# A change to a kernel

A Trainium2 kernel in Tile. Each change is traced through the code before it is run; then its result is given, and at the end why.

## The inputs

From the reference program:

~~~python
D_MODEL = 1024
BATCH = 1
SEQ = 1024
DEPTH = 1
CHUNK = 64
MIX_WIDTH = D_MODEL
POOL_WIDTH = D_MODEL // 2
POOL_GROUPS = 4
POOL_GROUP_DIM = POOL_WIDTH // POOL_GROUPS
POOL_WINDOWS = (2, 4, 8, 16)
GDN_WIDTH = MIX_WIDTH - POOL_WIDTH
GDN_HEADS = 4
GDN_HEAD_DIM = GDN_WIDTH // GDN_HEADS
CONV_WIDTH = 4
D_FF = 4 * D_MODEL
EPS = 1e-6
IN_WIDTH = POOL_WIDTH + 4 * GDN_WIDTH + 2 * GDN_HEADS
kernel_name = "hybrid_pool_gdn_trunk"
_drawn_inputs = setup_inputs
def setup_inputs(seed: int = 0) -> dict:
    key = jax.random.key(seed)
    ks = jax.random.split(key, 16)
    nrm = jax.random.normal
    H, Dh = GDN_HEADS, GDN_HEAD_DIM
    x = nrm(ks[0], (BATCH, SEQ, D_MODEL), jnp.float32)
    norm_mix = 1.0 + 0.02 * nrm(ks[1], (DEPTH, D_MODEL), jnp.float32)
    w_in = nrm(ks[2], (DEPTH, D_MODEL, IN_WIDTH), jnp.float32) * D_MODEL ** -0.5
    conv_w = nrm(ks[3], (DEPTH, CONV_WIDTH, 3 * GDN_WIDTH), jnp.float32) * CONV_WIDTH ** -0.5
    w_pool = nrm(ks[4], (DEPTH, POOL_GROUPS, POOL_GROUP_DIM, POOL_GROUP_DIM), jnp.float32) * POOL_GROUP_DIM ** -0.5
    pool_scale = 1.0 + 0.1 * nrm(ks[5], (DEPTH, POOL_WIDTH), jnp.float32)
    a_log = jnp.log(jax.random.uniform(ks[6], (DEPTH, H), jnp.float32, 1.0, 16.0))
    dt = jnp.exp(jax.random.uniform(ks[7], (DEPTH, H), jnp.float32, math.log(1e-3), math.log(1e-1)))
    dt_bias = dt + jnp.log(-jnp.expm1(-dt))
    gdn_norm = 1.0 + 0.02 * nrm(ks[8], (DEPTH, Dh), jnp.float32)
    w_out = nrm(ks[9], (DEPTH, MIX_WIDTH, D_MODEL), jnp.float32) * MIX_WIDTH ** -0.5
    norm_mlp = 1.0 + 0.02 * nrm(ks[10], (DEPTH, D_MODEL), jnp.float32)
    w_up = nrm(ks[11], (DEPTH, D_MODEL, D_FF), jnp.float32) * D_MODEL ** -0.5
    w_down = nrm(ks[12], (DEPTH, D_FF, D_MODEL), jnp.float32) * D_FF ** -0.5
    norm_final = 1.0 + 0.02 * nrm(ks[13], (D_MODEL,), jnp.float32)
    return {"x": x, "norm_mix": norm_mix, "w_in": w_in, "conv_w": conv_w, "w_pool": w_pool,
            "pool_scale": pool_scale, "a_log": a_log, "dt_bias": dt_bias, "gdn_norm": gdn_norm,
            "w_out": w_out, "norm_mlp": norm_mlp, "w_up": w_up, "w_down": w_down,
            "norm_final": norm_final}
def setup_inputs(seed=0):
    import zlib
    import numpy as np
    out = dict(_drawn_inputs(seed))
    spreads = {}
    factors = {'norm_mix': 3.284,
     'gdn_norm': 20.044,
     'norm_mlp': 11.431,
     'norm_final': 20.313,
     'pool_scale': 2.874}
    for name, (base, spread) in spreads.items():
        noise = np.random.default_rng([zlib.crc32(name.encode()), seed]).standard_normal(out[name].shape)
        drawn = base * np.exp(spread * noise) if base else spread * noise
        out[name] = __import__('jax').numpy.asarray(drawn.astype(out[name].dtype))
    for name, factor in factors.items():
        out[name] = (out[name] * factor).astype(out[name].dtype)
    return out
~~~

## The kernel

This version passes the check below. Parts that the changes do not touch are left out, as marked.

~~~python
from contextlib import ExitStack
import concourse.bass as bass
import concourse.tile as tile
from concourse import mybir
from concourse._compat import with_exitstack
F32 = mybir.dt.float32
F32R = mybir.dt.float32r
F16 = mybir.dt.float16
AF = mybir.ActivationFunctionType
ALU = mybir.AluOpType
PSUM = bass.MemoryType.PSUM
P = 128
D = 1024
S = 1024
FF = 4096
KT = D // P
NT = S // P
NH = 4
HALF = 512
CH = HALF // P
EPS = 1e-6
@with_exitstack
def hybrid_trunk(ctx, tc, x, norm_mix, w_in, conv_w, w_pool, pool_scale, a_log, dt_bias,
                 gdn_norm, w_out, norm_mlp, w_up, w_down, norm_final, out):
    nc = tc.nc
    V, A, G, T = nc.vector, nc.scalar, nc.gpsimd, nc.tensor
    class Clocked:
        now = 0.0
        def matmul(self, out, lhsT, rhs, start, stop, goes_on=False):
            n = 1
            for d in rhs.shape[1:]:
                n *= d
            rate = {F16: n, F32R: n if n >= 256 else 4 * n}.get(rhs.dtype, 4 * max(n, P))
            self.now += rate / 2400
            T0.matmul(out, lhsT, rhs, start=start, stop=stop, skip_group_check=goes_on)
        def transpose(self, out, in_, identity):
            self.now += 2 * P / 2400
            T0.transpose(out, in_, identity)
# ... lines 39 to 42 left out
    def opened(**kw):
        c = tc.tile_pool(**kw)
        return c, c.__enter__()
    def close(c):
        c.__exit__(None, None, None)
    const = ctx.enter_context(tc.tile_pool(name="const", bufs=1))
    ws = ctx.enter_context(tc.tile_pool(name="ws", bufs=2))
    big = ctx.enter_context(tc.tile_pool(name="big", bufs=9))
    psa = ctx.enter_context(tc.tile_pool(name="psa", bufs=2, space=PSUM))
    def acc_bank():
        return psa.tile([P, HALF], F32, name="acc", tag="acc")
    def big_tile(nm, shape, dt=F32):
        return big.tile([P] + shape, dt, name=nm, tag="big")
    xin = {}
    def load_x(i):
        xin[i] = []
        for j in range(2):
            t = big_tile("xin", [2, D])
            for e in range(2):
                r0 = (CH * i + 2 * j + e) * P
                nc.sync.dma_start(out=t[:, e, :], in_=x2[r0:r0 + P, :])
            xin[i].append(t)
    ident = const.tile([P, P], F32, name="ident")
    G.memset(ident, 1.0)
    G.affine_select(ident, ident, pattern=[[-1, P]], compare_op=ALU.is_equal, fill=0.0, base=0, channel_multiplier=1)
    mhalf = const.tile([P, 4], F32, name="mhalf")
# ... lines 69 to 71 left out
    upc, upp = opened(name="up", bufs=1)
    cvc, cvp = opened(name="cv", bufs=2, side="right")
    def turned(nm, *srcs):
        n = sum(src.shape[0] for src in srcs)
        rows = cvp.tile([n, P], F32, name=f"r{nm}", tag="cy")
        r0 = 0
        for src in srcs:
            nc.sync.dma_start(out=rows[r0:r0 + src.shape[0]], in_=src)
            r0 += src.shape[0]
        return rows, const.tile([P, n], F32, name=nm)
    def turn_rows(rows, cols):
        n = cols.shape[-1]
        pc = work_bank()
        T.transpose(pc[:, :n], rows, ident[:n, :n])
        A.copy(cols, pc[:, :n])
    def work_bank():
        return psg.tile([P, HALF], F32, name="bank", tag="bank")
# ... lines 89 to 94 left out
    def split_w(src, shape, eng, hp=None, ht="wh", lt="wl", bufs=5, rp=None, rbufs=3):
        raw = (rp or ws).tile(shape, F32, name="raw", tag="raw", bufs=rbufs)
        last["load"] = nc.sync.dma_start(out=raw, in_=src)
        hp = hp or ws
        hi = hp.tile(shape, F32R, name=ht, tag=ht, bufs=bufs)
        lo = hp.tile(shape, F32R, name=lt, tag=lt, bufs=bufs)
        A.copy(hi, raw)
        eng.tensor_tensor(lo, raw, hi.bitcast(F32), op=ALU.subtract)
        return hi, lo
    def mm3(acc, wh, wl, mh, ml, first, last, goes_on=False):
        T.matmul(acc, wh, mh, first, False, goes_on)
        T.matmul(acc, wh, ml, False, False, goes_on)
        T.matmul(acc, wl, mh, False, last, goes_on)
    def mm3_steps(acc, wh, wl, mh, ml, first, last):
        T.matmul(acc, wh, mh, start=first, stop=False)
        yield
        T.matmul(acc, wh, ml, start=False, stop=False)
        yield
        T.matmul(acc, wl, mh, start=False, stop=last)
        yield
    def rsqrt(s):
        n = s.shape[-1]
        last["rsqrt"] = G.tensor_tensor(s, s, mhalf[:, :n], op=ALU.pow)
    def rms_rstd(src, junk, st):
        A.activation(junk, src, AF.Square, accum_out=st)
        V.tensor_scalar(st, st, 1.0 / D, EPS, op0=ALU.mult, op1=ALU.add)
        rsqrt(st)
    def rms_tokens(src, xn):
        st = ws.tile([P, 1], F32, name="st", tag="st", bufs=4)
        rms_rstd(src, xn, st)
        V.tensor_scalar(xn, src, st, None, op0=ALU.mult)
    def turn(xs, k, pt, js=range(4)):
        for j in js:
            T.transpose(pt[:, j * P:(j + 1) * P], xs[j][:, k * P:(k + 1) * P], ident)
    def weigh(pt, k, hi, lo, nw):
        A.activation(hi, pt, AF.Copy, scale=nw[:, k:k + 1])
        last["lo"] = V.scalar_tensor_tensor(lo, pt, nw[:, k:k + 1], hi, op0=ALU.mult, op1=ALU.subtract)
    def u_part(i, q):
        return [upp.tile([P, 4, HALF], F32R, name=f"u{m}{i}", tag=f"u{m}", bufs=2) for m in "hl"]
    def norm_u(i):
        xs = []
        for j in range(2):
            xn = big_tile("xn", [2, D])
            for e in range(2):
                rms_tokens(xin[i][j][:, e, :], xn[:, e, :])
                xs.append(xn[:, e, :])
        return xs
# ... lines 142 to 144 left out
    for j in range(4):
        if j == 3:
            T.transpose(banks[7][:, 3 * P:3 * P + KT], nmix_rows, ident[:KT, :KT])
            A.copy(nmix, banks[7][:, 3 * P:3 * P + KT])
        for k in range(KT):
            turn(xs, k, banks[k], [j])
# ... lines 151 to 157 left out
    wdp = ctx.enter_context(tc.tile_pool(name="wd", bufs=1, space=bass.MemoryType.DRAM))
    in_parts = {}
    def keep_parts(nm, pairs):
        kept = []
        for b, parts in enumerate(pairs):
            to = [wdp.tile(m.shape, F32, name=f"{nm}{b}{e}") for m, e in zip(parts, "hl")]
            for d, m in zip(to, parts):
                nc.sync.dma_start(out=d, in_=m.bitcast(F32))
            kept.append(to)
        return kept
    def load_parts(kept, pool=None):
        parts = []
        for m, tag in zip(kept, ("wh", "wl")):
            t = (pool or ws).tile(m.shape, F32R, name=tag, tag=tag, bufs=5)
            nc.sync.dma_start(out=t.bitcast(F32), in_=m)
            parts.append(t)
        return parts
    def in_weights(col, eng):
        if col in in_parts:
            return [load_parts(kept) for kept in in_parts[col]]
        wt = [split_w(wv[:, 2 * b:2 * b + 2, col:col + 256], [P, 2, 256], eng) for b in range(4)]
        in_parts[col] = keep_parts(f"wd{col}_", wt)
        return wt
# ... lines 181 to 187 left out
    pscale, gnorm, nmlp = cols[:, 48:52], const.tile([P, 1], F32, name="gnorm"), cols[:, 53:61]
    alog_b = const.tile([P, NH], F32, name="alog_b")
    dtb_b = const.tile([P, NH], F32, name="dtb_b")
    nc.sync.dma_start(out=alog_b, in_=a_log.broadcast_to([P, NH]))
    nc.sync.dma_start(out=dtb_b, in_=dt_bias.broadcast_to([P, NH]))
    wab_r = gp.tile([P, KT, 8], F32, name="wab_r")
    nc.sync.dma_start(out=wab_r, in_=w_in2[:, 2560:2568].rearrange("(k p) c -> p k c", p=P))
    wab = gp.tile([P, KT, 16], F32R, name="wab")
# ... lines 196 to 199 left out
    low_t = cvp.tile([P, P], F32, name="low_t", tag="cy")
    G.memset(low_t, 1.0)
    G.affine_select(low_t, low_t, pattern=[[-1, P]], compare_op=ALU.is_gt, fill=0.0, base=0, channel_multiplier=1)
    u_r = gp.tile([P, P], F32R, name="u_r")
    V.tensor_copy(u_r, low_t)
    ones_f = cvp.tile([P, P], F32, name="ones_f", tag="cy")
    G.memset(ones_f, 1.0)
    ones_r = gp.tile([P, P], F32R, name="ones_r")
    V.tensor_copy(ones_r, ones_f)
    ones_c = gp.tile([P, 1], F32, name="ones_c")
    G.memset(ones_c, 1.0)
    ident_h = gp.tile([P, P], F16, name="ident_h")
    V.tensor_copy(ident_h, ident)
    upto = gp.tile([P, P], F32, name="upto")
    V.tensor_tensor(upto, ones_f, low_t, op=ALU.subtract)
    upto_r = gp.tile([P, P], F32R, name="upto_r")
    V.tensor_copy(upto_r, upto)
    lev = []
    for l in range(7):
        b = 1 << l
        m = gp.tile([P, P], F16, name=f"lev{l}")
# ... lines 221 to 226 left out
        G.affine_select(m3, m3, pattern=[[-2 * b, nb], [0, 2 * b]], compare_op=ALU.is_ge, fill=0.0, base=-o,
                        channel_multiplier=1)
        G.affine_select(m3, m3, pattern=[[2 * b, nb], [0, 2 * b]], compare_op=ALU.is_gt, fill=0.0, base=o + b,
                        channel_multiplier=-1)
        G.affine_select(m, m, pattern=[[-1, P]], compare_op=ALU.not_equal, fill=1.0, base=0, channel_multiplier=1)
        lev.append(m)
    cnt_i = gp.tile([P, 16], mybir.dt.int32, name="cnt_i")
    G.iota(cnt_i, pattern=[[1, 16]], base=1, channel_multiplier=0)
    rcnt = gp.tile([P, 16], F32, name="rcnt")
    V.tensor_copy(rcnt, cnt_i)
    V.reciprocal(rcnt, rcnt)
    chalo = gp.tile([P, 12, 3], F32, name="chalo")
    phalo = gp.tile([P, NH, 16], F32, name="phalo")
    ready.close()
    flags, strands = {}, []
    def done(name, after=0.0):
        flags[name] = T.now + after
    def start(g):
        strands.append([g, T.now])
# ... lines 246 to 248 left out
                if st[1] not in flags:
                    continue
                st[1] = flags[st[1]]
            if st[1] <= T.now:
                try:
                    r = next(st[0])
                    st[1] = r if isinstance(r, str) else T.now + r
                except StopIteration:
                    strands.remove(st)
                return True
        return False
    def run(dense):
        for r in dense:
            until = T.now + (r if isinstance(r, float) else 0.0)
            while T.now < until or isinstance(r, str) and not flags.get(r, T.now + 1) <= T.now:
                if not advance():
                    T.now += 0.1
            while advance():
                pass
    def finish():
        while strands:
            if not advance():
                T.now += 0.1
    sm = [P, CH, NH]
    def gates(i, hi, lo, res):
        def small(nm, dt=F32, keep=False):
            return gp.tile(sm, dt, name=f"{nm}{i}" if keep else nm, tag=f"{nm}{i}" if keep else nm)
        pa = work_bank()
        for k in range(KT):
            T.matmul(pa[:16], wab[:, k, :], hi[k], start=(k == 0), stop=False)
            T.matmul(pa[:16], wab[:, k, :], lo[k], start=False, stop=(k == KT - 1))
        abT = cvp.tile([16, HALF], F32, name="abT", tag="cy")
        A.copy(abT, pa[:16])
        yield 3.0
        pa = work_bank()
        for c in range(CH):
            T.transpose(pa[:, c * 16:(c + 1) * 16], abT[:, c * P:(c + 1) * P], ident[:16, :16])
        ab2 = gp.tile([P, CH, 16], F32, name="ab2", tag="ab2")
        A.copy(ab2, pa[:, :CH * 16].rearrange("p (c e) -> p c e", e=16))
        ab = gp.tile([P, CH, 8], F32, name="ab", tag="ab")
        V.tensor_tensor(ab, ab2[:, :, 0:8], ab2[:, :, 8:16], op=ALU.add)
        ga, gr, ge, gu, gs = small("ga"), small("gr"), small("ge"), small("gu"), small("gs")
        g_hi, g_lo = small("g_hi", F32R, True), small("g_lo", F32R, True)
        beta, kds, egl, eg, neg = (small(nm, keep=True) for nm in ("beta", "kds", "egl", "eg", "neg"))
        V.tensor_tensor(ga, ab[:, :, 0:4], dtb_b.unsqueeze(1).broadcast_to(sm), op=ALU.add)
        V.tensor_scalar(gs, ga, -1.0, None, op0=ALU.mult)
        V.tensor_tensor(gs, ga, gs, op=ALU.max)
        A.activation(ge, gs, AF.Exp, scale=-1.0)
        V.tensor_scalar(gu, ge, 1.0, None, op0=ALU.add)
        V.tensor_scalar(gs, gu, -1.0, None, op0=ALU.add)
        V.tensor_tensor(gs, ge, gs, op=ALU.subtract)
        V.reciprocal(gr, gu)
        V.tensor_tensor(gs, gs, gr, op=ALU.mult)
        A.activation(gu, gu, AF.Ln)
        V.tensor_tensor(gu, gu, gs, op=ALU.add)
        V.tensor_scalar(ga, ga, 0.0, None, op0=ALU.max)
        V.tensor_tensor(ga, ga, gu, op=ALU.add)
        V.tensor_tensor(ga, ga, alog_b.unsqueeze(1).broadcast_to(sm), op=ALU.mult)
        V.tensor_copy(g_hi, ga)
        V.tensor_tensor(g_lo, ga, g_hi, op=ALU.subtract)
        A.activation(ge, ab[:, :, 4:8], AF.Exp, scale=-1.0)
        V.tensor_scalar(ge, ge, 1.0, None, op0=ALU.add)
        V.reciprocal(beta, ge)
        yield 7.5
        pg = work_bank()
        n = CH * NH
        for o, w in ((0, u_r), (n, ones_r), (2 * n, upto_r)):
            for first, g in ((True, g_hi), (False, g_lo)):
                T.matmul(pg[:, o:o + n], w, g.rearrange("p c h -> p (c h)"), start=first, stop=not first)
        A.activation(kds, pg[:, 0:n].rearrange("p (c h) -> p c h", h=NH), AF.Exp)
        V.tensor_tensor(kds, kds, beta, op=ALU.mult)
        A.activation(egl, pg[:, n:2 * n].rearrange("p (c h) -> p c h", h=NH), AF.Exp)
        A.activation(eg, pg[:, 2 * n:3 * n].rearrange("p (c h) -> p c h", h=NH), AF.Exp)
        V.tensor_scalar(neg, eg, -1.0, None, op0=ALU.mult)
        res[i] = g_hi, g_lo, beta, kds, egl, eg, neg
        done(f"gates{i}", 1.5)
    def conv_silu(i, acc, t, dst):
        cr = cvp.tile([P, 3 + HALF], F32, name="cr", tag="cr")
        if i == 0:
            V.memset(cr[:, 0:3], 0.0)
        else:
            V.tensor_copy(cr[:, 0:3], chalo[:, t, :])
        with tc.high_priority(offset=60):
            A.copy(cr[:, 3:], acc)
        if i == 0:
            V.tensor_copy(chalo[:, t, :], cr[:, HALF:HALF + 3])
        cy = cvp.tile([P, HALF], F32, name="cy", tag="cy")
        tap = [cols[:, e * 12 + t:e * 12 + t + 1] for e in range(4)]
        with tc.high_priority(offset=60):
            A.activation(cy, acc, AF.Copy, scale=tap[3])
        for e in range(3):
            V.scalar_tensor_tensor(cy, cr[:, e:e + HALF], tap[e], cy, op0=ALU.mult, op1=ALU.add)
        A.activation(dst, cy, AF.Tanh, scale=0.5)
        V.scalar_tensor_tensor(dst, dst, 1.0, cy, op0=ALU.add, op1=ALU.mult)
    def pool_group(i, acc, g, dst):
        w = 2 << g
        W = 16 + HALF
        pr = cvp.tile([P, W], F32, name="pr", tag="cr")
        if i == 0:
            V.memset(pr[:, 0:16], 0.0)
        else:
            V.tensor_copy(pr[:, 0:16], phalo[:, g, :])
        with tc.high_priority(offset=60):
            last["pr"] = A.copy(pr[:, 16:], acc)
        if i == 0:
            V.tensor_copy(phalo[:, g, :], pr[:, HALF:HALF + 16])
        cur, n = pr, 1
        while n < w:
            nxt = cvp.tile([P, W], F32, name="nxt", tag="cy")
            V.tensor_copy(nxt[:, 0:n], cur[:, 0:n])
            V.tensor_tensor(nxt[:, n:], cur[:, n:], cur[:, :W - n], op=ALU.add)
            cur, n = nxt, 2 * n
        o = 16
        if i == 0:
            hd = gp.tile([P, 16], F32, name="hd", tag="gr")
            V.tensor_scalar(hd, rcnt, 1.0 / w, None, op0=ALU.max)
            V.tensor_tensor(hd, hd, cur[:, 16:32], op=ALU.mult)
            V.tensor_tensor(pr[:, 16:32], hd, pr[:, 16:32], op=ALU.subtract)
            o = 32
        V.scalar_tensor_tensor(pr[:, o:], cur[:, o:], 1.0 / w, pr[:, o:], op0=ALU.mult, op1=ALU.subtract)
        wr = cvp.tile([P, P], F32, name="wr", tag="wr", bufs=1)
        with tc.issue_after(last["pr"].ins):
            nc.sync.dma_start(out=wr, in_=w_pool[0, g])
        wgh = cvp.tile([P, P], F32R, name="wgh", tag="wgh", bufs=1)
        wgl = cvp.tile([P, P], F32R, name="wgl", tag="wgl", bufs=1)
        V.tensor_copy(wgh, wr)
        V.tensor_tensor(wgl, wr, wgh, op=ALU.subtract)
        ph = cvp.tile([P, HALF], F32R, name="ph", tag="ph", bufs=1)
        pl = cvp.tile([P, HALF], F32R, name="pl", tag="pl", bufs=1)
        A.copy(ph, pr[:, 16:])
        V.tensor_tensor(pl, pr[:, 16:], ph, op=ALU.subtract)
        yield 8.0 + g
        pp = work_bank()
        mm3(pp, wgh, wgl, ph, pl, True, True)
        A.activation(dst, pp, AF.Copy, scale=pscale[:, g:g + 1])
        done(f"p{i}{g}", 1.5)
    qT, kT, vT, zT, pT = {}, {}, {}, {}, {}
    COL = {"q": (512, qT), "k": (1024, kT), "v": (1536, vT), "z": (2048, zT), "p": (0, pT)}
    def project(i, what, eng, between=None):
        c0, dst = COL[what]
        hi, lo = u[i]
        dst[i] = big_tile(f"{what}T", [NH, HALF])
        for j in range(2):
            if j and between:
                yield from between()
            col = c0 + 256 * j
            wt = first_weights if i == 0 and what == "k" and j == 0 else in_weights(col, eng)
            acc = [acc_bank(), acc_bank()]
            for q in range(2):
                if i == 1 and what == "k" and j == 0:
                    yield f"u1{q}"
                for t in range(2):
                    for k in range(4 * q, 4 * q + 4):
                        wh, wl = (m[:, k % 2, t * P:(t + 1) * P] for m in wt[k // 2])
                        yield from mm3_steps(acc[t], wh, wl, hi[k], lo[k], k == 0, k == KT - 1)
                    if q == 0:
                        continue
                    h = 2 * j + t
                    d = dst[i][:, h, :]
                    if what == "p":
                        start(pool_group(i, acc[t], h, d))
                    elif what == "z":
                        with tc.high_priority(offset=60):
                            A.activation(d, acc[t], AF.Tanh, scale=0.5)
                            V.scalar_tensor_tensor(d, d, 1.0, acc[t], op0=ALU.add, op1=ALU.mult)
                    else:
                        conv_silu(i, acc[t], "qkv".index(what) * 4 + h, d)
                if i == 0 and what == "p" and j == 1:
                    done(f"u0{q}")
        done(f"{what}{i}", 6.0)
    SLACK = 2.0
    KHOP = 8.0
    gts = {}
    hs = [P, NH, P]
    def bc(m):
        return m.unsqueeze(1).broadcast_to(hs)
    def bcol(m):
        return m.unsqueeze(2).broadcast_to(hs)
    def flat(m):
        return m.rearrange("p h c -> p (h c)")
    def gt(nm, bufs=1, dt=F32, shape=hs, tag=None):
        return gp.tile(shape, dt, name=nm, tag=tag or nm, bufs=bufs)
    def bank():
        return work_bank().rearrange("p (h c) -> p h c", h=NH)
    def mm(acc, lhsT, rhs, start=True, stop=True):
        for h in range(NH):
            T.matmul(acc[:, h, :], lhsT[:, h, :], rhs[:, h, :], start=start, stop=stop)
    def tr(acc, src):
        for h in range(NH):
            T.transpose(acc[:, h, :], src[:, h, :], ident)
    def squares(src, acc):
        junk = gt("junk", dt=F16, shape=[P, P])
        for h in range(NH):
            A.activation(junk, src[:, h, :], AF.Square, accum_out=acc[:, h:h + 1])
    def of_half(m, c):
        return m[c // CH][:, :, (c % CH) * P:(c % CH + 1) * P]
    def prepare(c, r):
        g_hi, g_lo, beta, kds, egl, eg, neg = (m[:, c % CH, :] for m in gts[c // CH])
        rh, rl = gt("rh", dt=F32R), gt("rl", dt=F32R)
        for dst, gg in ((rh, g_hi), (rl, g_lo)):
            for h in range(NH):
                A.activation(dst[:, h, :], upto, AF.Copy, scale=gg[:, h:h + 1].bitcast(F32))
        yield 2.0 * SLACK
        pd, pk = bank(), bank()
        T.matmul(pd, u_r, flat(rh), start=True, stop=False)
        T.matmul(pd, u_r, flat(rl), start=False, stop=True)
        tr(pk, of_half(kT, c))
        dec = gt("dec")
        A.activation(dec, pd, AF.Exp)
        G.tensor_tensor(dec, dec, bc(upto), op=ALU.mult)
        ds = gt("ds", tag="rh")
        G.tensor_tensor(ds, dec, bc(ident), op=ALU.subtract)
        rk = gt("rk", 2, shape=[P, NH])
        squares(pk, rk)
        V.tensor_scalar(rk, rk, 4 * EPS, None, op0=ALU.add)
        rsqrt(rk)
        kn = gt("kn")
        V.tensor_tensor(kn, pk, bcol(rk), op=ALU.mult)
        yield KHOP
        pn = bank()
        tr(pn, kn)
        knT = gt("knT", 2)
        A.copy(knT, pn)
        kd = gt("kd", 2)
        G.tensor_tensor(kd, kn, bcol(kds), op=ALU.mult)
        yield 1.2 * SLACK
        pm = bank()
        mm(pm, knT, knT)
        m = gt("m")
        for h in range(NH):
            V.scalar_tensor_tensor(m[:, h, :], pm[:, h, :], beta[:, h:h + 1], ds[:, h, :], op0=ALU.mult, op1=ALU.mult)
        m1, m2 = gt("m1", 2, F16), gt("m2", 2, F16)
        V.tensor_copy(m1, m)
        G.tensor_tensor(m2, m, m1, op=ALU.subtract)
        V.tensor_tensor(m1, m1, bc(ident_h), op=ALU.add)
        r.update(m1=m1, m2=m2, kd=kd, egl=egl, beta=beta, knT=knT, dec=dec, eg=eg, neg=neg)
        done(f"prepared{c}", 2.5 * SLACK)
    def query(c, r):
        qc = of_half(qT, c)
        sq = gt("sq")
        A.activation(sq, qc, AF.Square)
        yield 1.0 * SLACK
        pa, ps = bank(), work_bank()
        mm(pa, r["knT"], qc)
        for h in range(NH):
            T.matmul(ps[:, h:h + 1], sq[:, h, :], ones_c, start=True, stop=True)
        at = gt("at", 2)
        for h in range(NH):
            V.scalar_tensor_tensor(at[:, h, :], pa[:, h, :], r["beta"][:, h:h + 1], r["dec"][:, h, :], op0=ALU.mult,
                                   op1=ALU.mult)
        qe = gt("qe", 3, shape=[P, NH])
        V.tensor_scalar(qe, ps[:, 0:NH], 4 * EPS, EPS * P, op0=ALU.add, op1=ALU.mult)
        r.update(qe=qe, at=at)
        done(f"queried{c}")
    def invert(c, r):
        m1 = r["m1"]
        t, tt = gt("t", 3, F16), gt("tt", 3, F16)
        V.tensor_tensor(tt, m1, bc(lev[0]), op=ALU.mult)
        yield 1.0 * SLACK
        pt = bank()
        for h in range(NH):
            T.matmul(pt[:, h, :], tt[:, h, :], ident_h, start=True, stop=True)
        A.copy(t, pt)
        yield 0.9 * SLACK
        for l in range(1, 7):
# ... lines 514 to 521 left out
            t, tt = gt("t", 3, F16), gt("tt", 3, F16)
            A.copy(t, pt)
            A.copy(tt, ptt)
            if l < 6:
                yield 1.0 * SLACK
        r.update(t=t, tt=tt)
        done(f"inverted{c}", 1.0 * SLACK)
    def correct(c, r):
# ... lines 530 to 535 left out
        V.tensor_tensor(ee, bc(ident), pe, op=ALU.subtract)
# ... lines 537 to 540 left out
        V.tensor_tensor(hh, p1, tt, op=ALU.add)
# ... lines 542 to 549 left out
        V.tensor_tensor(ti, p2, tt, op=ALU.add)
        v = gt("v")
        A.activation(v, pv, AF.Copy, scale=0.5)
        r.update(v=v, ti=ti)
        done(f"corrected{c}", 1.0 * SLACK)
    state = [None]
    def scan(c, r):
# ... lines 557 to 566 left out
        py = bank()
        mm(py, r["ti"], w)
        y = gt("y")
        A.copy(y, py)
        yield 1.0 * SLACK
        if c < NT - 1:
# ... lines 573 to 584 left out
        if old is not None:
            pq, on = bank(), gt("on", tag="w")
            mm(pq, of_half(qT, c), old)
            A.copy(on, po)
            for h in range(NH):
                V.scalar_tensor_tensor(on[:, h, :], pq[:, h, :], r["eg"][:, h:h + 1], on[:, h, :], op0=ALU.mult,
# ... lines 591 to 596 left out
        on = po if old is not None else gt("on", tag="w")
        V.tensor_tensor(on, po, bcol(so), op=ALU.mult)
# ... lines 599 to 601 left out
        tr(pt, on)
        A.activation(of_half(qT, c), pt, AF.Copy, scale=gnorm)
        done(f"o{c}", 1.5)
    made = [{} for _ in range(NT)]
    def prepares():
        for c in range(NT):
            if c % CH == 0:
                yield f"k{c // CH}"
                yield f"gates{c // CH}"
            if c:
                yield f"queried{c - 1}"
            if c > 1:
                yield f"scan{c - 2}"
            yield from prepare(c, made[c])
    def queries():
        for c in range(NT):
            yield f"prepared{c}"
            if c % CH == 0:
                yield f"q{c // CH}"
            yield from query(c, made[c])
    def inverts():
        for c in range(NT):
            yield f"prepared{c}"
            yield from invert(c, made[c])
    def corrects():
        for c in range(NT):
            yield f"inverted{c}"
            yield from correct(c, made[c])
    def scans():
        for c in range(NT):
            yield f"corrected{c}"
            yield f"queried{c}"
            yield from scan(c, made[c])
    def second_u(xs):
        for q in range(2):
            yield f"u0{q}"
            th, tl = u_part(1, q)
            for k in range(4):
                pt = work_bank()
                turn(xs, 4 * q + k, pt)
                weigh(pt, 4 * q + k, th[:, k, :], tl[:, k, :], nmix)
                u[1][0].append(th[:, k, :])
                u[1][1].append(tl[:, k, :])
                yield 0.5
            done(f"u1{q}", 1.0)
    wov = w_out2.rearrange("(k p) n -> p k n", p=P)
    ht, pools = [], {}
    def load_h(i):
        for j in range(2):
            t = big_tile("h", [2, D])
            for e in range(2):
                r0 = (CH * i + 2 * j + e) * P
                nc.sync.dma_start(out=t[:, e, :], in_=x2[r0:r0 + P, :])
            ht.extend([t[:, 0, :], t[:, 1, :]])
    def wout_weights(n, ks):
        return [split_w(wov[:, k, n * HALF:(n + 1) * HALF], [P, HALF], V,
                        *((pools["wo"], "woh", "wol", 4) if k >= 4 else ())) for k in ks]
    def gate_out(t):
        i, cs = t // CH, (t % CH) * P
        o = qT[i][:, :, cs:cs + P]
        G.tensor_tensor(o, o, zT[i][:, :, cs:cs + P], op=ALU.mult)
    def out_split(t):
        i, cs = t // CH, (t % CH) * P
        mh = pools["mo"].tile([P, KT, P], F32R, name="mh", tag="mh")
        ml = pools["mo"].tile([P, KT, P], F32R, name="ml", tag="ml")
        for o, src in ((0, pT), (4, qT)):
            A.copy(mh[:, o:o + 4, :], src[i][:, :, cs:cs + P])
            V.tensor_tensor(ml[:, o:o + 4, :], src[i][:, :, cs:cs + P], mh[:, o:o + 4, :], op=ALU.subtract)
        return mh, ml
    def out_proj(t, n, wt, bank, parts=None):
        mh, ml = parts or out_split(t)
        acc = bank()
        ks = list(wt if isinstance(wt, dict) else range(KT))
        for k in ks:
            wh, wl = wt[k]
            yield from mm3_steps(acc, mh[:, k, :], ml[:, k, :], wh, wl, k == ks[0], k == ks[-1])
        hsl = ht[t][:, n * HALF:(n + 1) * HALF]
        V.tensor_tensor(hsl, acc, hsl, op=ALU.add)
    def out_proj2(t, n, wt, parts):
        accs = [acc_bank(), acc_bank()]
        q = KT // 2
        for e, k in ([(0, k) for k in range(q)] + [s for k in range(q) for s in ((1, k), (0, q + k))]
                     + [(1, q + k) for k in range(q)]):
            mh, ml = parts[e]
            yield from mm3_steps(accs[e], mh[:, k, :], ml[:, k, :], *wt[k], k == 0, k == KT - 1)
            if k == KT - 1:
                hsl = ht[t + e][:, n * HALF:(n + 1) * HALF]
                V.tensor_tensor(hsl, accs[e], hsl, op=ALU.add)
    def gated(ts):
        for t in ts:
            yield f"o{t}"
            gate_out(t)
            yield 1.0
            done(f"g{t}", 0.5)
    wt, wo_parts = {}, []
    def late_cols():
        yield 4.0
        turn_rows(rows, cols)
        V.tensor_scalar(gnorm, cols[:, 52:53], 0.5, None, op0=ALU.mult)
    def conv_done():
        for g in range(NH):
            yield f"p1{g}"
        close(cvc)
        pools["moc"], pools["mo"] = opened(name="mo", bufs=2, side="right")
        start(gated(range(CH)))
    def dense():
# ... lines 708 to 733 left out
        for n in range(2):
            if n:
                wt[1] = wout_weights(1, range(KT))
            for t in range(0, CH, 2):
                if not n and t:
                    yield f"g{t}"
                    yield f"g{t + 1}"
# ... lines 741 to 747 left out
    def norm_v(i, j):
        xn = big_tile("xn2", [2, D])
        for e in range(2):
            rms_tokens(ht[CH * i + 2 * j + e], xn[:, e, :])
        return [xn[:, 0, :], xn[:, 1, :]]
# ... lines 753 to 760 left out
    TH, TL = {}, {}
    wpc, wp = opened(name="wp", bufs=5, side="right", reuse_waits="tile")
    u2c, u2p = opened(name="u2", bufs=1, side="right", reuse_waits="tile")
    ub = [P, 4, HALF]
    for i in (1, 2):
        TH[i], TL[i] = (u2p.tile(ub, F32R, name=f"t{m}{i}") for m in "hl")
    R = {21: u2p.tile(ub, F32, name="r21", tag="r21"), 11: big_tile("r11", [4, HALF])}
    def whole(g):
        for _ in g:
            pass
    def turn_first(xs):
        for k in range(KT):
            pt = acc_bank() if k < 2 else work_bank()
            turn(xs, k, pt)
            i, j = (1, k) if k < 4 else (2, k - 4)
            weigh(pt, k, TH[i][:, j, :], TL[i][:, j, :], nmlp)
            A.activation(R[11 if k < 4 else 21][:, j, :], pt, AF.Copy, scale=nmlp[:, k:k + 1])
    turn_first(xs)
    whole(out_proj(NT - 1, 1, wt[1], acc_bank, parts))
    wt[0] = {k: load_parts(wo_parts[k], wp if k >= 4 else ws) for k in (4, 5, 6, 7, 0, 1, 2, 3)}
    whole(out_proj(4, 0, wt[0], work_bank))
    whole(out_proj(5, 0, wt[0], work_bank))
    ys = norm_v(1, 0)
    whole(out_proj(6, 0, wt[0], work_bank))
    whole(out_proj(7, 0, wt[0], work_bank))
    close(pools["moc"])
    close(pools["woc"])
    u3c, u3p = opened(name="u3", bufs=1, side="right", reuse_waits="tile")
    u3 = lambda nm, dt: u3p.tile(ub, dt, name=nm, tag="u3", bufs=6)
    TH[3], TL[3], TH[6], TL[6] = (u3(nm, F32R) for nm in ("th3", "tl3", "th6", "tl6"))
    R[2], R[12] = (u3(f"r{n}", F32) for n in (2, 12))
    hdp = ctx.enter_context(tc.tile_pool(name="hd", bufs=1, space=bass.MemoryType.DRAM))
    NPAIR = FF // 256
    NS = NPAIR // 2
    hd = [{i: hdp.tile([P, 2, HALF], F32, name=f"hd{s}_{i}") for i in range(1, 8)} for s in range(NS)]
    wuv = w_up2.rearrange("(k p) f -> p k f", p=P)
    n_c = 0
    def c_tile(nm):
        nonlocal n_c
        n_c += 1
        return ws.tile([P, HALF], F32, name=nm, tag="wh" if n_c % 2 else "wl", bufs=5)
    turned_banks = {}
    def weighed(r, k, x):
        V.scalar_tensor_tensor(r, turned_banks[k], nmlp[:, k:k + 1], x, op0=ALU.mult, op1=ALU.subtract)
    def parts_of(i, src):
        for j in range(4):
            A.copy(TH[i][:, j, :], src[j])
            V.tensor_tensor(TL[i][:, j, :], src[j], TH[i][:, j, :].bitcast(F32), op=ALU.subtract)
    def rows_of(r):
        return [R[r][:, j, :] for j in range(4)]
    def turn_second(ys):
        TH[5], TL[5] = (big_tile(f"t{m}5", [4, HALF], F32R) for m in "hl")
        for k in range(KT):
            pt = turned_banks[k] = acc_bank() if k in (0, 1, 6, 7) else work_bank()
            turn(ys, k, pt)
        for k in range(4):
            A.activation(R[12][:, k, :], turned_banks[k], AF.Copy, scale=nmlp[:, k:k + 1])
            weighed(R[11][:, k, :], k, R[11][:, k, :])
        parts_of(5, rows_of(11))
        for j in range(4):
            weighed(R[2][:, j, :], 4 + j, R[11][:, j, :])
    def operands_3():
        R[4] = [c_tile("r4") for _ in range(4)]
        for j in range(4):
            G.tensor_tensor(R[4][j], R[21][:, j, :], R[2][:, j, :], op=ALU.subtract)
            weigh(turned_banks[4 + j], 4 + j, TH[3][:, j, :], TL[3][:, j, :], nmlp)
    def operands_6():
        parts_of(6, rows_of(2))
    def operands_7():
        for j in range(4):
            weighed(R[12][:, j, :], 4 + j, R[12][:, j, :])
        TH[7], TL[7] = u3("th7", F32R), big_tile("tl7", [4, HALF], F32R)
        parts_of(7, rows_of(12))
    def operands_4():
        TH[4], TL[4] = u2p.tile(ub, F32R, name="th4", tag="r21"), u3("tl4", F32R)
        parts_of(4, R[4])
    def split(src, shape, hp, ht, lt, bufs, eng=V):
        hi = hp.tile(shape, F32R, name=ht, tag=ht, bufs=bufs)
        lo = hp.tile(shape, F32R, name=lt, tag=lt, bufs=bufs)
        A.copy(hi, src)
        eng.tensor_tensor(lo, src, hi.bitcast(F32), op=ALU.subtract)
        return hi, lo
    raws, tmp, made2 = {}, {}, set()
    def up_load(p):
        raws[p] = big_tile("wu", [KT, 256])
        nc.sync.dma_start(out=raws[p], in_=wuv[:, :, p * 256:(p + 1) * 256])
    def first_load(p):
        r = ws.tile([P, 4, P], F32, name="raw", tag="raw", bufs=3)
        nc.sync.dma_start(out=r, in_=wuv[:, :4, p * 256:p * 256 + P])
        return split(r, [P, 4, P], wp if p else ws, "wh", "wl", 5, G)
    def up_ready(p, i):
        r = raws[p]
        a11, a12, a21, a22 = r[:, :4, :P], r[:, 4:, :P], r[:, :4, P:], r[:, 4:, P:]
        eng = G
        if i == 1:
            eng.tensor_tensor(a21, a21, a22, op=ALU.add)
        if i == (3 if p < 2 else 6):
            eng.tensor_tensor(a11, a21, a11, op=ALU.subtract)
        if i == 3 and p < 2:
            eng.tensor_tensor(a12, a12, a11, op=ALU.subtract)
        src = {1: a11, 2: a12, 3: a12, 4: a22, 5: a21, 6: a11, 7: a11}[i]
        if i == 7:
            eng.tensor_tensor(a11, a22, a11, op=ALU.subtract)
        if i == 1 and p < 2:
            out = first_parts[p]
        else:
            out = split(src, [P, 4, P], wp, "wh", "wl", 5, G if p < 2 else V)
        made2.add((p, i))
        if p > 1 and i in (2, 6) and {(p, 2), (p, 6)} <= made2:
            eng.tensor_tensor(a12, a12, a11, op=ALU.subtract)
        return out
    late = []
    first_parts = [first_load(p) for p in range(2)]
    ys += norm_v(1, 1)
    def keep(p, i, t):
        if p == NPAIR - 1 and i != 1:
            late.append((p, i, t))
        else:
            store(p, i, t)
    def store(p, i, t):
        nc.sync.dma_start(out=hd[p // 2][i][:, p % 2, :], in_=t)
    def hidden(src, dst):
        A.activation(dst, src, AF.Relu)
        A.activation(dst, dst, AF.Square)
    def combine(p):
        m = tmp.pop(p)
        h11, h21, h22, h12 = m["h11"], m["p1"], m["v5"], m["u2"]
        s1, s2, s4 = c_tile("s1"), c_tile("s2"), c_tile("s4")
        V.tensor_tensor(s1, h12, h22, op=ALU.add)
        keep(p, 5, s1)
        V.tensor_tensor(s2, s1, h11, op=ALU.subtract)
        keep(p, 6, s2)
        V.tensor_tensor(h12, h11, h12, op=ALU.subtract)
        keep(p, 7, h12)
        V.tensor_tensor(s4, h21, s2, op=ALU.subtract)
        keep(p, 3, s4)
    def second_u2(m, acc):
        if "u2" in m:
            V.tensor_tensor(m["u2"], acc, m["u2"], op=ALU.add)
            hidden(m["u2"], m["u2"])
        else:
            m["u2"] = ws.tile([P, HALF], F32, name="u2", tag="raw", bufs=3)
            V.tensor_tensor(m["u2"], acc, m["p1"], op=ALU.add)
    def up_product(p, i, w):
        m = tmp.setdefault(p, {})
        if i in (1, 6, 5):
            m[{1: "a", 6: "b", 5: "c"}[i]] = work_bank()
        acc = m[{1: "a", 2: "a", 6: "b", 7: "b", 4: "b", 5: "c", 3: "c"}[i]]
        for j in range(4):
            mm3(acc, w[0][:, j, :], w[1][:, j, :], TH[i][:, j, :], TL[i][:, j, :], i in (1, 6, 5) and j == 0, j == 3,
                i not in (1, 6, 5))
        if i == 1:
            m["p1"] = c_tile("p1")
            A.copy(m["p1"], acc)
        elif i == 2:
            m["h11"] = c_tile("h11")
            hidden(acc, m["h11"])
            keep(p, 1, m["h11"])
        elif i == 6:
            second_u2(m, acc)
        elif i == 5:
            m["v5"] = c_tile("v5") if p == 1 else ws.tile([P, HALF], F32, name="v5", tag="raw", bufs=3)
            V.tensor_tensor(m["v5"], acc, m["p1"], op=ALU.add)
        elif i == 7:
            V.tensor_tensor(m["v5"], acc, m["v5"], op=ALU.add)
            hidden(m["v5"], m["v5"])
            keep(p, 4, m["v5"])
        elif i == 3:
            second_u2(m, acc)
        else:
            V.tensor_tensor(m["p1"], acc, m["p1"], op=ALU.add)
            hidden(m["p1"], m["p1"])
            keep(p, 2, m["p1"])
            combine(p)
    wdv = w_down2.rearrange("(s q e p) n -> s e p q n", s=NS, q=2, e=2)
    first_down = []
    def load_first_down():
        t = big_tile("d1", [4, HALF])
        nc.sync.dma_start(out=t[:, 0:2, :], in_=hd[0][1])
        nc.sync.dma_start(out=t[:, 2:4, :], in_=wdv[0][0][:, :, 0:HALF])
        first_down.append(t)
    def split_first_down():
        t = first_down.pop()
        hi, lo = (big_tile(f"d1{m}", [4, HALF], F32R) for m in "hl")
        for q in (0, 2):
            A.copy(hi[:, q:q + 2, :], t[:, q:q + 2, :])
            V.tensor_tensor(lo[:, q:q + 2, :], t[:, q:q + 2, :], hi[:, q:q + 2, :].bitcast(F32), op=ALU.subtract)
        first_down.extend((hi[:, q, :], lo[:, q, :], hi[:, 2 + q, :], lo[:, 2 + q, :]) for q in range(2))
    order = [(0, 1), (1, 1), lambda: turn_second(ys), (0, 2), (1, 2), operands_3, (0, 5), (1, 5), operands_6, (0, 3), (1, 3), operands_7,
             (0, 6), (1, 6), operands_4, (0, 7), (1, 7), (0, 4), (1, 4)]
    N_FIRST = 14
    for p in range(2, NPAIR):
        order += [(p, i) for i in (1, 6, 2, 5, 7, 3, 4)]
    order.insert(-5, load_first_down)
    order.insert(-3, split_first_down)
    LEAD = 2
    ready = {}
    todo = [e for e in order if not callable(e)]
    loaded = done_n = 0
    def get_ready(upto):
        nonlocal done_n, loaded
        while done_n < min(upto, len(todo)):
            p, i = todo[done_n]
            while loaded <= min(max(p + (p > 1), 1), NPAIR - 1):
                up_load(loaded)
                loaded += 1
            ready[(p, i)] = up_ready(p, i)
            if (p, i) == (0, 4):
                up_load(loaded)
                loaded += 1
            done_n += 1
    used = 0
    in_order = ExitStack()
    for e in order:
        if e == (0, 1):
            get_ready(3)
            in_order.enter_context(tc.manual_schedule(engines={
                mybir.EngineType.PE, mybir.EngineType.DVE, mybir.EngineType.Activation, mybir.EngineType.Pool}))
        elif used == N_FIRST:
            in_order.close()
        if callable(e):
            e()
            get_ready(used + 2 + LEAD)
            continue
        get_ready(used + 1 + LEAD)
        up_product(*e, ready.pop(e))
        used += 1
    close(u3c)
    close(u2c)
    nfc, nf = opened(name="nf", bufs=1, side="right", reuse_waits="tile")
    xrc, xr = opened(name="xr", bufs=4, side="right", reuse_waits="tile")
    wrc, wr = opened(name="wr", bufs=4, side="right", reuse_waits="tile")
    spc, sp = opened(name="sp", bufs=3, side="right", reuse_waits="tile")
    pair2 = [P, 2, HALF]
    nfin = nf.tile([P, D], F32, name="nfin")
    LOADS = {1: (11,), 2: (21,), 6: (22,), 5: (12, 11), 7: (22, 12), 3: (22,), 4: (21,)}
    kept, raw_x, raw_w = [], {}, {}
    def down_load(i, s):
        if (i, s) == (1, 0):
            return
        w = raw_w[(i, s)] = []
        for n, blk in enumerate(LOADS[i]):
            e, c = blk // 10 - 1, blk % 10 - 1
            src = wdv[s][e][:, :, c * HALF:(c + 1) * HALF]
            if n:
                t = [ws.tile([P, HALF], F32, name="w2", tag=tag, bufs=5) for tag in ("wh", "wl")]
                for q in range(2):
                    nc.sync.dma_start(out=t[q], in_=src[:, q, :])
            else:
                t = wr.tile(pair2, F32, name="w", tag="w")
                nc.sync.dma_start(out=t, in_=src)
            w.append(t)
        x = raw_x[(i, s)] = xr.tile(pair2, F32, name="x", tag="x")
        last["load"] = nc.sync.dma_start(out=x, in_=hd[s][i])
    def down_ready(i, s):
        if (i, s) == (1, 0):
            return first_down
        x, w = raw_x.pop((i, s)), raw_w.pop((i, s))
        t = w[0]
        if i == 5:
            if s % 2 == 0:
                kept.append(big_tile("kept", [4, HALF]))
            t = kept[s // 2][:, 2 * (s % 2):2 * (s % 2) + 2, :]
            for q in range(2):
                V.tensor_tensor(t[:, q, :], w[0][:, q, :], w[1][q], op=ALU.subtract)
        elif i == 6:
            t = kept[s // 2][:, 2 * (s % 2):2 * (s % 2) + 2, :]
            V.tensor_tensor(t, w[0], t, op=ALU.subtract)
        elif i == 7:
            for q in range(2):
                V.tensor_tensor(t[:, q, :], w[0][:, q, :], w[1][q], op=ALU.subtract)
        elif i == 4:
            V.tensor_tensor(t, w[0], kept[s // 2][:, 2 * (s % 2):2 * (s % 2) + 2, :], op=ALU.subtract)
        (sh, sl), (th, tl) = (split(o, pair2, sp, f"{m}h", f"{m}l", 3) for o, m in ((x, "s"), (t, "t")))
        return [(sh[:, q, :], sl[:, q, :], th[:, q, :], tl[:, q, :]) for q in range(2)]
    TARGET = {1: (0, 0), 6: (0, 1), 7: (1, 1), 4: (1, 0), 2: (0, 0), 5: (1, 1), 3: (0, 1)}
    chains = {}
    def down_sums(i, t, sets, first, last):
        acc = chains[("a" if i in (1, 6, 7, 4) else "b", t)]
        ts = slice(t * P, (t + 1) * P)
        units = [u for ops in sets for u in ops]
        for n, (sh, sl, th, tl) in enumerate(units):
            mm3(acc, sh[:, ts], sl[:, ts], th, tl, first and i in (1, 2, 5) and n == 0, last and n == len(units) - 1,
                i not in (1, 2, 5))
        if last:
            m, n = TARGET[i]
            hsl = ht[CH * m + t][:, n * HALF:(n + 1) * HALF]
            with tc.high_priority(offset=200):
                V.tensor_tensor(hsl, acc, hsl, op=ALU.add)
            if i in (3, 7, 4):
                final(CH * m + t, [0, 1] if i == 3 else [1] if i == 7 else [0], i != 7)
    stats, fins = {}, {}
    ends = big_tile("ends", [CH, HALF])
    def final(t, ns, last):
        if t not in stats:
            stats[t] = const.tile([P, 2], F32, name="stf", tag="stf", bufs=8)
        st = stats[t]
        for n in ns:
            sl = slice(n * HALF, (n + 1) * HALF)
            junk = nf.tile([P, HALF], F32, name="junk", tag="junk", bufs=2)
            A.activation(junk, ht[t][:, sl], AF.Square, scale=1.0 / 32, accum_out=st[:, n:n + 1])
            fin = fins[t, n] = ends[:, t % CH, :] if t >= CH and n == 0 else ht[t][:, sl]
            V.tensor_tensor(fin, ht[t][:, sl], nfin[:, sl], op=ALU.mult)
        if last:
# ... lines 1065 to 1067 left out
            nc.sync.dma_start(out=out2[t * P:(t + 1) * P, :HALF], in_=fins[t, 0])
            A.activation(ht[t][:, HALF:], ht[t][:, HALF:], AF.Copy, scale=st[:, 0:1])
            nc.sync.dma_start(out=out2[t * P:(t + 1) * P, HALF:], in_=ht[t][:, HALF:])
    todo = [(i, s) for i in (1, 2, 5, 6, 7, 3, 4) for s in range(NS)]
    ready, n_loaded, n_made = {}, 0, 0
    for n, (i, s) in enumerate(todo):
# ... lines 1074 to 1076 left out
        if late:
            with tc.issue_after(last["load"].ins):
                while late:
                    store(*late.pop(0))
        if n == 8:
            nc.sync.dma_start(out=nfin, in_=norm_final.rearrange("(o n) -> o n", o=1).broadcast_to([P, D]))
        while n_made < min(n + 3, len(todo)):
            ready[todo[n_made]] = down_ready(*todo[n_made])
            n_made += 1
        if s == 0 and i in (1, 2, 5):
            for t in range(4):
                chains[("a" if i == 1 else "b", t)] = acc_bank() if i != 1 and t < 2 else work_bank()
        if (i, s) == (4, NS - 2):
            continue
# ... lines 1091 to 1101 left out
_INS = ['x', 'norm_mix', 'w_in', 'conv_w', 'w_pool', 'pool_scale', 'a_log', 'dt_bias', 'gdn_norm',
        'w_out', 'norm_mlp', 'w_up', 'w_down', 'norm_final']
_OUTS = [((1, 1024, 1024), 'float32')]
def kernel(**inputs):
# ... lines 1106 to 1112 left out
    for name in _INS:
        a = _np.ascontiguousarray(inputs[name])
        arrays[f"in_{name}_dram"] = a
        args.append(nc.dram_tensor(f"in_{name}_dram", a.shape, _mybir.dt.from_np(a.dtype), kind="ExternalInput").ap())
    for i, (shape, dtype) in enumerate(_OUTS):
        dt = _mybir.dt.from_np(_np.dtype(dtype))
        args.append(nc.dram_tensor(f"out_{i}_dram", shape, dt, kind="ExternalOutput").ap())
    with _tile.TileContext(nc, schedule_with_timeline_sim=True) as tc:
        hybrid_trunk(tc, *args)
    r = _run(nc, [arrays], core_ids=[0])
# ... lines 1123 to 1125 left out
~~~

## The check

Each version is built for the chip and then run in the instruction-level simulator with its race detector on. The run must end, and the outputs must be finite and agree with the reference within bounds. A version can fail by a data race, a semaphore race, a deadlock, NaN or inf, wrong values, a read of memory that it has not written, or a refusal by the build. The simulator fills memory that was never written with NaN and refuses most reads of bytes that still belong to an earlier tile. Tile gives a tile its slot at its first write; tiles of one tag take their slots in the order in which the code first writes them, while other ready work may be reordered; a deadlock over slots is found when the kernel is built. The race detector takes semaphore waits and drains, with what follows from them, as order. Queue order serves between TensorE's matmuls and transposes, except in the row-tile case below; on another engine it does not order a compute instruction's write after an earlier compute instruction's read, whatever the distance. It also counts as data races, when nothing orders them, two engines on one PSUM bank and 32-partition quadrant, reads included; two matmuls from different row tiles of one tiling mode into one bank and quadrant; and two Pool instructions in which different Q7 cores both read or both write the same 16 partitions, the cores being counted from each operand's start partition. A wait on an engine's compute instruction covers its earlier compute instructions. Most reads of SBUF or PSUM bytes last written under another tensor's name are refused, padding included.

## Change 1, to the kernel above

~~~diff
--- before.py
+++ after.py
@@ -334,8 +334,7 @@
             V.tensor_copy(chalo[:, t, :], cr[:, HALF:HALF + 3])
         cy = cvp.tile([P, HALF], F32, name="cy", tag="cy")
         tap = [cols[:, e * 12 + t:e * 12 + t + 1] for e in range(4)]
-        with tc.high_priority(offset=60):
-            A.activation(cy, acc, AF.Copy, scale=tap[3])
+        A.activation(cy, cr[:, 3:], AF.Copy, scale=tap[3])
         for e in range(3):
             V.scalar_tensor_tensor(cy, cr[:, e:e + HALF], tap[e], cy, op0=ALU.mult, op1=ALU.add)
         A.activation(dst, cy, AF.Tanh, scale=0.5)
@@ -408,9 +407,12 @@
                     if what == "p":
                         start(pool_group(i, acc[t], h, d))
                     elif what == "z":
-                        with tc.high_priority(offset=60):
-                            A.activation(d, acc[t], AF.Tanh, scale=0.5)
-                            V.scalar_tensor_tensor(d, d, 1.0, acc[t], op0=ALU.add, op1=ALU.mult)
+                        z = acc[t]
+                        if i == 0:
+                            z = cvp.tile([P, 3 + HALF], F32, name="zr", tag="cr")[:, 3:]
+                            A.copy(z, acc[t])
+                        A.activation(d, z, AF.Tanh, scale=0.5)
+                        V.scalar_tensor_tensor(d, d, 1.0, z, op0=ALU.add, op1=ALU.mult)
                     else:
                         conv_silu(i, acc[t], "qkv".index(what) * 4 + h, d)
                 if i == 0 and what == "p" and j == 1:
@@ -851,7 +853,7 @@
     def up_ready(p, i):
         r = raws[p]
         a11, a12, a21, a22 = r[:, :4, :P], r[:, 4:, :P], r[:, :4, P:], r[:, 4:, P:]
-        eng = G
+        eng = V if p < 2 and i in (3, 7) else G
         if i == 1:
             eng.tensor_tensor(a21, a21, a22, op=ALU.add)
         if i == (3 if p < 2 else 6):
@@ -864,7 +866,7 @@
         if i == 1 and p < 2:
             out = first_parts[p]
         else:
-            out = split(src, [P, 4, P], wp, "wh", "wl", 5, G if p < 2 else V)
+            out = split(src, [P, 4, P], wp, "wh", "wl", 5, G if p < 2 and i in (2, 5) else V)
         made2.add((p, i))
         if p > 1 and i in (2, 6) and {(p, 2), (p, 6)} <= made2:
             eng.tensor_tensor(a12, a12, a11, op=ALU.subtract)
@@ -965,7 +967,7 @@
                 up_load(loaded)
                 loaded += 1
             ready[(p, i)] = up_ready(p, i)
-            if (p, i) == (0, 4):
+            if (p, i) == (1, 3):
                 up_load(loaded)
                 loaded += 1
             done_n += 1
~~~

### Trace

1. Diff, hunk by hunk.
 - `conv_silu`: `cy` is now made from `cr[:, 3:]` (tag `cr`, 2 slots), not from PSUM `acc`. Its high-priority wrapper goes.
 - `project`, "z": for `i == 0` a new tile `zr` [128, 515], tag `cr`, takes `acc[t]` first. For `i == 1` `acc[t]` is read directly, without the priority.
 - `up_ready`: `eng` becomes V for p < 2 and i in (3, 7).
 - `split` inside `up_ready`: for p < 2 the low part goes to V except for i in (2, 5).
 - `get_ready`: the extra `up_load(loaded)`, which loads pair 2 into tag `big` (9 slots), fires at (1, 3) instead of (0, 4).

2. Hunk 1. Are all bytes of `cr[:, 3:]` written before the read? `A.copy(cr[:, 3:], acc)` fills 512 columns, and the new `A.activation(cy, cr[:, 3:], AF.Copy, scale=tap[3])` reads the same 512. It is a ScalarE read after a ScalarE write of a tracked tile, so Tile supplies the wait. Both operands are fp32 in SBUF and the value equals `acc`. The removed block held no manual wait, only a priority. One reader of the PSUM bank remains.

3. Hunk 2. The slice `[:, 3:]` starts at byte 12, a multiple of 4. Columns 0 to 2 of `zr` are never written; are they read? Both readers take `z`, which is the slice, so no. Is the pool open for i = 0? `close(cvc)` follows the flags `p10` to `p13`, set by second-half pool groups. The exact place of z0 lies in the left-out part of `dense`, but the guard `i == 0` avoids `cvp` in the second half. Could the slots cycle? A `cr` tile is read only by instructions that its own block traces: `pool_group` finishes with `pr` at `V.tensor_tensor(pl, pr[:, 16:], ph, ...)` before its yield, so nothing holds both slots across a later `zr`. This closes on the printed lines.

4. Hunk 3. For (0, 3), V does `a11 = a21 - a11`, then `a12 = a12 - a11`, all SBUF fp32, starting at partition 0. Writing over in1 uses the same pattern as the input, one element at a time. The Trainium skill's section on VectorE modes says `tensor_tensor` has no 2-port mode, so the half-split overlap hazard does not arise. a21 was updated by G at i = 1; that is a cross-engine read, and Tile adds the semaphore. Values do not change. For i = 7, `a11 = a22 - a11` is likewise unchanged in value.

5. Hunk 4. V computes `lo = src - hi` into `wl`, with `hi` written by A. The operands are legal and the arithmetic is the same. The `wh`/`wl` tiles in `wp` are requested in the same order.

6. Hunk 5. When does (1, 3) become ready? `todo` begins 0:(0,1), 1:(1,1), 2:(0,2), 3:(1,2), 4:(0,5), 5:(1,5), 6:(0,3), 7:(1,3), 8:(0,6), 9:(1,6), 10:(0,7), 11:(1,7), 12:(0,4), 13:(1,4). With `LEAD = 2`:
 - start: `get_ready(3)` gives indices 0 to 2 and loads wu0 and wu1;
 - after `turn_second`, used = 2: `get_ready(6)` gives up to 5;
 - after `operands_3`, used = 4: `get_ready(8)` gives 6 and 7. (1, 3) is reached, so `up_load(2)` is now traced here;
 - after `operands_6`, used = 6: `get_ready(10)`, up to 9;
 - after `operands_7`, used = 8: `get_ready(12)`, up to 11;
 - after `operands_4`, used = 10: `get_ready(14)`, which includes (0, 4). The old load was traced here.
 The load thus moves from after `operands_7` to before it.

7. What else uses tag `big` between? `operands_7` makes `big_tile("tl7", ...)`. First-write order in the tag changes from tl7, wu2 to wu2, tl7.

8. Count of `big` slots at the start of the loop. Four `h` tiles (two per `load_h`, each holding two entries of `ht`) live to the end, since `down_sums` and `final` use every `ht[t]`. `r11` makes one. The two `xn2` tiles of `ys` make two. wu0 and wu1 make two. Total 9, equal to `bufs=9`. The projection tiles are dead: `out_split` last read `qT` and `pT` before this.

9. `turn_second`: its transposes are the last readers of the two `xn2` tiles, then `parts_of(5, ...)` writes th5 and tl5 into those slots. `weighed(R[2][:, j, :], 4 + j, R[11][:, j, :])` is the last reader of r11. Live afterwards: h×4, th5, tl5, wu0, wu1 = 8, one free.

10. Old order: tl7 takes the ninth slot, wu2 comes after (0, 4), the last reader of wu0, and reuses its slot. The count agrees with the passing constant.

11. New order: wu2 takes the ninth slot (that of r11). Live: h×4, th5, tl5, wu0, wu1, wu2 = 9. Then `parts_of(7, rows_of(12))` must first-write tl7 with V. Which slot can be released before it?
 - h: no, they are updated in the down phase.
 - th5, tl5: every pair has a product with i = 5, so they live through p = 15.
 - wu0: `src` for i = 4 is `a22` of `raws[0]`, and i = 7 reads a22 and a11. Both are traced after `operands_7`, as step 6 shows.
 - wu1: the same, for (1, 7) and (1, 4).
 - wu2: its readers are the (2, i) preparations, later still.

12. Could the wu0 readers run ahead of the tl7 write? From (0, 1) until used = 14, `tc.manual_schedule` covers PE, DVE, Activation and Pool, so these engines keep code order. The tl7 write is a DVE `tensor_tensor`. The wu0 readers at i = 7 and i = 4 include DVE instructions: `eng = V` at i = 7, and the V `lo` at i = 4, both behind that write. DVE waits for a slot that only later DVE instructions release. Could wu2 yield to tl7? It is a DMA on SP outside the manual list, but tiles of one tag are first written in code order, so wu2 goes first. The cycle does not depend on timing.

13. Other tags: `th7` takes the slot of r2 in `u3`, whose readers precede it; `tl4` takes that of r12, read in `parts_of(7)`. Neither offers tl7 a slot, since tl7 is in `big`.

14. Weighing. Hunks 1 to 4 keep values and tracked order. Hunk 5 makes wu2 occupy the last free `big` slot before tl7, while wu0 cannot be freed until after tl7 is written. The cycle exists on every schedule and should be found when the kernel is built. The forecast is a slot deadlock at the tl7 write.

Verdict before the run: it deadlocks (chance of passing: 4 in 100).

### Result

The version deadlocked.

~~~text
DeadlockException: Deadlock detected!
Tile tl7_6162 (needed by I-6164, InstTensorTensor from kernel.py::810) is waiting for a slot of tag 'big' of pool 'big' (bufs=9); all of that tag's slots are held by h_4649, h_4652, h_5321, h_5324, th5_5951, tl5_5952, wu_5905, wu_5907, wu_6081.
If the tiles on a line above must be live at the same time, raise bufs= for their tag or give some of them another tag.
  line 1122, in kernel: with _tile.TileContext(nc, schedule_with_timeline_sim=True) as tc:
~~~

## Trying a fix

Steps 10 to 12 found this fault: tl7_6162 lacks a slot of tag 'big' (bufs=9), and wu_6081 is pair 2's load, made early by `(p, i) == (1, 3)`. The other eight holders match step 11. The load must follow wu0's last readers, at (0, 4).

~~~diff
--- before.py
+++ after.py
@@ -968,5 +968,5 @@
                 loaded += 1
             ready[(p, i)] = up_ready(p, i)
-            if (p, i) == (1, 3):
+            if (p, i) == (0, 4):
                 up_load(loaded)
                 loaded += 1
~~~

With the load traced after (0, 4), tl7 takes the ninth slot and wu2 inherits wu0's, whose readers all precede it, the new VectorE ones included. No tile or byte is added. A fault hidden behind the build stop could still come from the moved splits or from zr, but wl still waits only for products five preparations back, already traced, and Tile orders the in-place updates. Passing is likely. Chance of passing: 93 in 100.

The patched version passed the check.

The run confirms that the load at (0, 4) ends the slot cycle, and the patch cures the fault; it was not run on a chip. It gives up hunk 5, the earlier load, and keeps hunks 1 to 4, which the passing run tested together but no run tested one by one. "The load must follow wu0's last readers" is too strong for its place in the code: tracing it after `tl7`'s first write, as at (0, 7), should suffice, though no run tried that.

## Why change 1 failed

The deciding rule is the check's: tiles of one tag are first written in the order in which the code writes them. `tc.manual_schedule` adds that the DVE keeps code order, so readers behind a blocked write cannot free its slot. Before the change, the load at (0, 4) was traced after `operands_7`, so `tl7` had the free slot and the load waited for a slot whose readers were all ahead of it.

On a chip. The build stops while the instructions are being ordered, so no program exists and nothing reaches a chip.

The trace in hindsight. The forecast was right, by the real cause. Steps 11 and 12 decided it, and both hold. The recount agrees: 4 + 1 + 2 + 2 = 9 at the loop start, 8 after `turn_second`, 9 once pair 2 is loaded. Step 3 rested partly on the left-out part of `dense` for the place of the z projection, and said so. The patched version differs from the failing one only in the load's trigger, so its pass also clears, for the check, the `zr` tile and the moves to V, taken together.

To carry over. When a load is moved earlier in a shared slot tag, count the live tiles at its new place and list every first write of that tag it now precedes. Then check that a slot for each can be released by instructions that do not wait for that write, neither through a dependence nor through the code order of a manually scheduled engine.
